# A change to a kernel

A Trainium2 kernel in Tile. Each change is traced through the code before it is run; then its result is given, and at the end why.

## The inputs

From the reference program:

~~~python
D_MODEL = 2048
BATCH = 1
SEQ = 256
DEPTH = 1
ATTN_WIDTH = D_MODEL // 2
HEAD_DIM = 64
N_DIFF_HEADS = ATTN_WIDTH // (2 * HEAD_DIM)
SSM_WIDTH = D_MODEL // 2
SSM_GROUP = 16
N_SSM_GROUPS = SSM_WIDTH // SSM_GROUP
SSM_STATE = 64
D_FF = -(-8 * D_MODEL // (3 * 256)) * 256
IN_COLS = 3 * ATTN_WIDTH + SSM_WIDTH + 2 * D_MODEL
Q_BLOCK = 128
EPS = 1e-6
DT_MIN = 1e-3
DT_MAX = 1e-1
NEG_INF = -1e30
kernel_name = "hybrid_diffattn_s5_gated_block"
_first_inputs = setup_inputs
_narrow_inputs = setup_inputs
~~~

The reference program's inputs, by name, type and shape:

~~~text
x: float32 [1, 256, 2048]
w_in: float32 [1, 2048, 8192]
lambda_q1: float32 [1, 64]
lambda_k1: float32 [1, 64]
lambda_q2: float32 [1, 64]
lambda_k2: float32 [1, 64]
subln_w: float32 [1, 128]
ssm_a_re: float32 [1, 64, 64]
ssm_a_im: float32 [1, 64, 64]
ssm_log_dt: float32 [1, 64]
ssm_b_re: float32 [1, 64, 64, 16]
ssm_b_im: float32 [1, 64, 64, 16]
ssm_c_re: float32 [1, 64, 16, 64]
ssm_c_im: float32 [1, 64, 16, 64]
ssm_d: float32 [1, 64, 16]
w_glu: float32 [1, 1024, 1024]
b_glu: float32 [1, 1024]
w_attn_branch: float32 [1, 1024, 2048]
w_ssm_branch: float32 [1, 1024, 2048]
w_out: float32 [1, 2048, 2048]
norm_mix_pre: float32 [1, 2048]
norm_mix_post: float32 [1, 2048]
w_ffn_gate: float32 [1, 2048, 5632]
w_ffn_up: float32 [1, 2048, 5632]
w_ffn_down: float32 [1, 5632, 2048]
norm_ffn_pre: float32 [1, 2048]
norm_ffn_post: float32 [1, 2048]
~~~

## The kernel

This version passes the check below. Parts that the changes do not touch are left out, as marked.

~~~python
import math
from contextlib import ExitStack
import concourse.bass as bass
import concourse.tile as tile
from concourse import mybir
from concourse.masks import make_identity
from concourse._compat import with_exitstack
F32 = mybir.dt.float32
F32R = mybir.dt.float32r
BF16 = mybir.dt.bfloat16
I32 = mybir.dt.int32
AF = mybir.ActivationFunctionType
ALU = mybir.AluOpType
AX = mybir.AxisListType
PSUM = bass.MemoryType.PSUM
P = 128
S = 256
DM = 2048
DFF = 5632
NH = 8
NG = 8
EPS = 1e-6
LAM_INIT = 0.8 - 0.6 * math.exp(0.0)
SIDE = 1.4
class InOrder:
    def __init__(self, tc, engine, pin):
        self.tc, self.engine, self.pin = tc, engine, pin
    def __getattr__(self, name):
        f = getattr(self.engine, name)
        def call(*a, **kw):
            ins = f(*a, **kw)
            return self.tc.keep_in_program_order(ins) if self.pin[0] else ins
        return call
class Block:
    def __init__(self, name, nk, load, lhs, evac, order=None, pre=None, post=None,
                 budget=0.0, alloc=None, mm=None, ensure=None, before=None):
        self.name, self.nk, self.load, self.lhs, self.evac = name, nk, load, lhs, evac
        self.order, self.pre, self.post, self.budget = order, pre, post, budget
        self.alloc, self.mm, self.ensure = alloc, mm, ensure
        self.before = before or {}
        self.sets, self.pairs = None, {}
def bank_order(nk, head=1, tail=2):
    steps = []
    banks = [(t, c) for t in range(2) for c in range(2)]
    if head:
        steps.append([(k, t, c) for t, c in banks for k in range(head)])
    for k in range(head, nk - tail):
        steps.append([(k, t, c) for t, c in banks])
    if tail:
        steps.append([(k, t, c) for t, c in banks for k in range(nk - tail, nk)])
    return steps
def token_order(nk, head=0, tail=0):
    steps = []
    if head:
        for t in range(2):
            for k in range(head):
                steps.append([(k, t, c) for c in range(2)])
    else:
        steps.append([(0, t, c) for t in range(2) for c in range(2)])
        head = 1
    for k in range(head, nk - tail):
        steps.append([(k, t, c) for t in range(2) for c in range(2)])
    for t in range(2):
        if tail:
            for c in range(2):
                steps.append([(k, t, c) for k in range(nk - tail, nk)])
    return steps
@with_exitstack
def hybrid_block_kernel(
    ctx: ExitStack,
    tc: tile.TileContext,
    x, w_in, lambda_q1, lambda_k1, lambda_q2, lambda_k2, subln_w,
    ssm_a_re, ssm_a_im, ssm_log_dt, ssm_b_re, ssm_b_im, ssm_c_re, ssm_c_im, ssm_d,
    w_glu, b_glu, w_attn_branch, w_ssm_branch, w_out, norm_mix_pre, norm_mix_post,
    w_ffn_gate, w_ffn_up, w_ffn_down, norm_ffn_pre, norm_ffn_post, out,
):
    nc = tc.nc
    pin = [True]
    V, A, T = (InOrder(tc, e, pin) for e in (nc.vector, nc.scalar, nc.tensor))
    G = nc.gpsimd
    dram = ctx.enter_context(tc.tile_pool(name="dram", bufs=1, space=bass.MemoryType.DRAM))
    stack_u = dram.tile([NG, 2, 3, 32, 2, S], F32, name="stack_u")
    stack_b = dram.tile([NG, 2, 3, 32, 2, 2, P], F32, name="stack_b")
    x, out = x[0], out[0]
    w_in, w_glu, w_wa, w_ws, w_out = w_in[0], w_glu[0], w_attn_branch[0], w_ssm_branch[0], w_out[0]
    w_g, w_u, w_d = w_ffn_gate[0], w_ffn_up[0], w_ffn_down[0]
    const = ctx.enter_context(tc.tile_pool(name="const", bufs=1))
    tpool = ctx.enter_context(tc.tile_pool(name="tpool", bufs=2))
    b8 = ctx.enter_context(tc.tile_pool(name="b8", bufs=6))
    acc_pool = ctx.enter_context(tc.tile_pool(name="acc", bufs=4, space=PSUM))
    side_pool = ctx.enter_context(tc.tile_pool(name="side", bufs=2, space=PSUM))
    ring = ctx.enter_context(tc.tile_pool(name="ring", bufs=1))
    gap = ctx.enter_context(tc.tile_pool(name="gap", bufs=1))
    phase = ctx.enter_context(ExitStack())
    mixp = phase.enter_context(tc.tile_pool(name="mixp", bufs=1))
    late = {}
    uid = [0]
    def nm(s):
        uid[0] += 1
        return f"{s}_{uid[0]}"
    def side():
        return side_pool.tile([P, 512], F32, tag="side", name=nm("side"))
    def side2():
        return side_pool.tile([P, 2, 512], F32, tag="side2", name=nm("side2"), bufs=1)
    cyc = dict(n=0, t=None)
    def side4():
        cyc["n"] += 1
        if cyc["n"] % 4 == 3:
            cyc["t"] = side2()
        return side() if cyc["n"] % 4 in (1, 2) else cyc["t"][:, 1 if cyc["n"] % 4 == 0 else 0, :]
    def big8(dtype=F32, shape=(P, 2048)):
        return b8.tile(list(shape), dtype, tag="b8", name=nm("b8"))
    def small(shape, tag, dtype=F32, bufs=1, pool=None):
        return (pool or mixp).tile(list(shape), dtype, tag=tag, name=nm(tag), bufs=bufs)
    class Scratch:
        def __init__(self, pieces):
            self.t = pieces
            self.at = [0] * len(pieces)
            self.tags = {}
        def tile(self, shape, dtype=F32, tag=None, name=None, bufs=1):
            n = 1
            for d in shape[1:]:
                n *= d
            key = (tag, n)
            if tag is None or key not in self.tags:
                i = next(i for i, a in enumerate(self.at) if a + n <= self.t[i].shape[1])
                self.tags[key] = (i, self.at[i])
                self.at[i] += n
            i, a = self.tags[key]
            v = self.t[i][:shape[0], a:a + n]
            if len(shape) == 3:
                v = v.rearrange("p (a b) -> p a b", a=shape[1])
            return v
    ga = gap.tile([P, 2, 2, 1024], F32, name="ga")
    flat = []
    state = dict(loaded=0, split=0, cap=None, pair=False)
    sums = ga[:, 0].rearrange("p a b -> p (a b)")
    raws, his, los = {}, {}, {}
    def do_load(i):
        blk, k = flat[i]
        if blk.sets:
            kind, kk = blk.sets[k]
            if kind == "D":
                r = ring.tile([P, 1, 1024], F32, tag="raw", name=nm("raw"), bufs=4)
                blk.load(kk, r)
                raws[i] = r[:, 0, :]
            elif kk not in blk.pairs:
                pair = [ga[:, 1, a, :].unsqueeze(1) for a in range(2)]
                for a, r in enumerate(pair):
                    blk.load(kk + a, r)
                blk.pairs[kk] = [r[:, 0, :] for r in pair]
                state["pair"] = True
            return 1
        if late.get("ffn") and i % 8 in (4, 6) and (blk.name != "down" or k >= 8):
            r = big8(shape=(P, 2, 1024))
            blk.load(k, r)
            raws[i], raws[i + 1] = r[:, 0, :], r[:, 1, :]
            return 2
        r = ring.tile([P, 1, 1024], F32, tag="raw", name=nm("raw"), bufs=4)
        blk.load(k, r)
        raws[i] = r[:, 0, :]
        return 1
    def do_split(i):
        blk, k = flat[i]
        if late and i % 5 >= 3:
            h = late["pool"].tile([P, 1024], F32R, tag="hi", name=nm("hi"), bufs=2)
            l = late["pool"].tile([P, 1024], F32R, tag="lo", name=nm("lo"), bufs=2)
        else:
            h = ring.tile([P, 1024], F32R, tag="hi", name=nm("hi"), bufs=3)
            l = ring.tile([P, 1024], F32R, tag="lo", name=nm("lo"), bufs=3)
        if i == 0:
            first_split(h, l, raws.pop(0))
            his[i], los[i] = h, l
            return
        if blk.ensure:
            blk.ensure(k)
        if blk.sets and blk.sets[k][0] != "D":
            kind, kk = blk.sets[k]
            r1, r2 = blk.pairs[kk]
            raw = dict(R2=r2, B1=r1[:, 0:512], T13=sums[:, 0:1024], T24=sums[:, 1024:2048])[kind]
        else:
            raw = raws.pop(i)
        his[i], los[i] = h, l
        h, l = h[:, 0:raw.shape[1]], l[:, 0:raw.shape[1]]
        A.copy(h, raw)
        V.tensor_tensor(l, raw, h.bitcast(F32), op=ALU.subtract)
        if blk.sets and blk.sets[k][0] == "B1":
            do_sums()
            state["pair"] = False
    def do_sums():
        pair = ga[:, 1].rearrange("p a (c n) -> p a c n", c=2)
        b21, b22 = pair[:, 1, 0], pair[:, 1, 1]
        t1, t3, t2, t4 = (sums[:, 512 * n:512 * n + 512] for n in range(4))
        V.tensor_tensor(sums[:, 0:1024].rearrange("p (a n) -> p a n", a=2), pair[:, :, 1], pair[:, 0], op=ALU.subtract)
        V.tensor_tensor(t2, b22, t1, op=ALU.subtract)
        V.tensor_tensor(t4, b21, t2, op=ALU.subtract)
    def ensure(i):
        ahead = min(i + (4 if late else 2 if i else 1), len(flat) - 1)
        hi_i = ahead if state["cap"] is None else min(ahead, state["cap"])
        last = min(ahead + (8 if late.get("ffn") else 4), len(flat) - 1)
        def loads():
            while state["loaded"] <= last:
                blk, k = flat[state["loaded"]]
                if blk.sets and blk.sets[k][0] == "R2" and state["pair"]:
                    break
                state["loaded"] += do_load(state["loaded"])
        loads()
        while state["split"] <= hi_i:
            do_split(state["split"])
            state["split"] += 1
            loads()
    def cap(blk, n, start=False):
        state["cap"] = None if n is None else blk.base + n
        if start:
            pin[0] = True
    def unpin():
        pin[0] = False
    tasks = []
    def pump(budget):
        was, pin[0] = pin[0], False
        while budget > 0 and tasks:
            try:
                r = next(tasks[0][1])
                if r == "switch":
                    tasks.append(tasks.pop(0))
                else:
                    budget -= r
            except StopIteration:
                tasks.pop(0)
        pin[0] = was
        return budget
    carry = [0.0]
    def drain(name):
        while any(n == name for n, _ in tasks):
            try:
                if next(tasks[0][1]) == "switch":
                    tasks.append(tasks.pop(0))
            except StopIteration:
                tasks.pop(0)
    def run_block(blk, base):
        if blk.pre:
            blk.pre()
        accs = blk.alloc() if blk.alloc else {
            (t, c): acc_pool.tile([P, 512], F32, tag="acc", name=nm("acc"))
            for t in range(2) for c in range(2)}
        seen = {}
        total = {}
        for st in blk.order:
            for m in st:
                key = blk.akey(m) if hasattr(blk, "akey") else (m[1], m[2])
                total[key] = total.get(key, 0) + 1
        queued = []
        for n_st, st in enumerate(blk.order):
            if n_st in blk.before:
                blk.before[n_st]()
            ensure(base + max(m[0] for m in st))
            for m in st:
                k, t, c = m
                key = blk.akey(m) if hasattr(blk, "akey") else (t, c)
                n = seen.get(key, 0)
                seen[key] = n + 1
                first, last = n == 0, n + 1 == total[key]
                h, l = his[base + k], los[base + k]
                if base == 0 and k < 3:
                    queued.append((accs[key], blk.lhs(k, t), h, l, slice(c * 512, c * 512 + 512), first, k))
                elif blk.mm:
                    blk.mm(m, accs, h, l, first, last)
                else:
                    xh, xl = blk.lhs(k, t)
                    ps = accs[key]
                    cs = slice(c * 512, c * 512 + 512)
                    T.matmul(ps, xh, h[:, cs], start=first, stop=False)
                    T.matmul(ps, xh, l[:, cs], start=False, stop=False)
                    T.matmul(ps, xl, h[:, cs], start=False, stop=last)
                if last:
                    blk.evac(key, accs)
            queued.sort(key=lambda q: (q[6], q[4].start))
            for n in range(3):
                for ps, x2, h, l, cs, first, _ in queued:
                    T.matmul(ps, x2[n // 2], (l if n == 1 else h)[:, cs], start=first and n == 0, stop=False)
            if base == 0 and st[0][0] == 1:
                pin[0] = False
            queued.clear()
            carry[0] += blk.budget * len(st) / 4.0
            carry[0] = min(pump(carry[0]), blk.budget) if tasks else 0.0
        for k in range(blk.nk):
            his.pop(base + k, None)
            los.pop(base + k, None)
        if blk.post:
            blk.post()
    def load_std(w, col):
        def f(k, r):
            nc.sync.dma_start(
                r, w[k * P:(k + r.shape[1]) * P, col:col + 1024].rearrange("(a p) c -> p a c", p=P))
        return f
    ident = const.tile([P, P], F32, name="ident")
    make_identity(nc, ident)
    identb = const.tile([P, P], BF16, name="identb")
    maskb = const.tile([P, P], BF16, name="maskb")
    half = const.tile([P, 4], F32, name="half")
    V.memset(half, -0.5)
    def transpose(dst, src, rows=P):
        T.transpose(dst, src, ident[:rows, :rows])
    xT_h = tpool.tile([P, 16, S], F32R, tag="T16", name="xT_h")
    xT_l = tpool.tile([P, 16, S], F32R, tag="T16", name="xT_l")
    xn = [big8(), big8()]
    wrow = const.tile([16, P], F32, name="wrow")
    A.dma_start(wrow, norm_mix_pre[0].rearrange("(a p) -> a p", p=P))
    prow = const.tile([96, P], F32, name="prow")
    r0 = 0
    rows = []
    for ap, n in ((norm_ffn_pre[0].rearrange("(a p) -> a p", p=P), 16),
                  (b_glu[0].rearrange("(a p) -> a p", p=P), 8),
                  (ssm_d[0].rearrange("(a g) h -> a (g h)", g=8), 8),
                  (ssm_a_re[0].rearrange("(a g) p -> a (g p)", g=2), 32),
                  (ssm_a_im[0].rearrange("(a g) p -> a (g p)", g=2), 32)):
        rows.append((ap, r0, n))
        r0 += n
    def load_x(cb):
        for t in range(2):
            nc.sync.dma_start(xn[t][:, cb * 512:cb * 512 + 512],
                              x[t * P:(t + 1) * P, cb * 512:cb * 512 + 512])
    def load_x0(cc):
        for t in range(2):
            nc.sync.dma_start(xn[t][:, cc:cc + 256], x[t * P:(t + 1) * P, cc:cc + 256])
    load_x0(0)
    A.activation(const.tile([P, 1], F32, name="pretab"), half[:, :1], AF.Identity)
    warm = big8(BF16, (P, P))
    V.memset(warm, 0.0)
    def warm_up(n):
        for _ in range(n):
            T.matmul(wps[:, :P], warm, warm, start=True, stop=True)
    wps = side()
    warm_up(20)
    wmix = const.tile([P, 16], F32, name="wmix")
    ps = side()
    transpose(ps[:, :16], wrow, 16)
    V.tensor_copy(wmix, ps[:, :16])
    par = const.tile([P, 96], F32, name="par")
    wffn, bglu, dT, are, aim = (par[:, a:b] for a, b in ((0, 16), (16, 24), (24, 32), (32, 64), (64, 96)))
    ssx = const.tile([P, 2, 4], F32, name="ssx")
    def x_transposes(kk):
        ps = side4()
        for j in range(2):
            for t in range(2):
                k = 2 * kk + j
                transpose(ps[:, j * S + t * P:j * S + t * P + P], xn[t][:, k * P:(k + 1) * P])
        return ps
    def x_hi(k, ps):
        c = k % 2 * S
        A.activation(xT_h[:, k, :], ps[:, c:c + S], AF.Identity, scale=wmix[:, k:k + 1])
    def x_lo(k, ps):
        c = k % 2 * S
        V.scalar_tensor_tensor(xT_l[:, k, :], ps[:, c:c + S], wmix[:, k:k + 1],
                               xT_h[:, k, :].bitcast(F32), op0=ALU.mult, op1=ALU.subtract)
    def x_piece(kk):
        ps = x_transposes(kk)
        for k in (2 * kk, 2 * kk + 1):
            x_hi(k, ps)
            x_lo(k, ps)
    def make_rstd(ss, n, tag, inv):
        ms = const.tile([P, n], F32, name=nm(tag + "m"))
        V.tensor_scalar(ms, ss, inv, EPS, op0=ALU.mult, op1=ALU.add)
        r = const.tile([P, n], F32, name=nm(tag))
        G.tensor_tensor(r, ms, half[:, :n], op=ALU.pow)
        return r
    hold = {}
    def x_norm(i):
        if 0 <= i < 8:
            t, cb = i % 2, i // 2
            tc.keep_in_program_order(A.activation(
                small([P, 512], "prob", bufs=2), xn[t][:, cb * 512:cb * 512 + 512], AF.Square,
                accum_out=ssx[:, t, cb:cb + 1]))
        if i == 7:
            tot = const.tile([P, 2], F32, name="ssxt")
            V.tensor_reduce(tot, ssx, axis=AX.X, op=ALU.add)
            hold["rstd"] = make_rstd(tot, 2, "rstdx", 1.0 / DM)
    def dve_exp(dst, src, n, pool):
        M = 12582912.0 + 127.0
        t = {k: pool.tile([P, n], F32, tag=f"ex{k}", name=nm("ex")) for k in "xkrp"}
        V.tensor_scalar(t["x"], src, -87.0, 89.0, op0=ALU.max, op1=ALU.min)
        V.tensor_scalar(t["k"], t["x"], 1.4426950408889634, M, op0=ALU.mult, op1=ALU.add)
        V.tensor_scalar(t["p"], t["k"], M, None, op0=ALU.subtract)
        V.scalar_tensor_tensor(t["r"], t["p"], -0.693359375, t["x"], op0=ALU.mult, op1=ALU.add)
        V.scalar_tensor_tensor(t["r"], t["p"], 2.12194440e-4, t["r"], op0=ALU.mult, op1=ALU.add)
        V.tensor_scalar(t["p"], t["r"], 1.0 / 5040, None, op0=ALU.mult)
        for c in (1.0 / 720, 1.0 / 120, 1.0 / 24, 1.0 / 6, 0.5, 1.0):
            V.scalar_tensor_tensor(t["p"], t["p"], c, t["r"], op0=ALU.add, op1=ALU.mult)
        V.tensor_scalar(t["k"].bitcast(I32), t["k"].bitcast(I32), 23, None, op0=ALU.logical_shift_left)
        V.scalar_tensor_tensor(dst, t["p"], 1.0, t["k"], op0=ALU.add, op1=ALU.mult)
    def dve_sincos(s_out, c_out, th, n, pool):
        M = 12582912.0
        t = {k: pool.tile([P, n], F32, tag=f"sc{k}", name=nm("sc")) for k in "qnzsca"}
        q, nn, z, s, c, a = (t[k] for k in "qnzsca")
        V.tensor_scalar(q, th, 2.0 / math.pi, M, op0=ALU.mult, op1=ALU.add)
        V.tensor_scalar(nn, q, M, None, op0=ALU.subtract)
        hp = math.pi / 2
        import struct
        def trunc(v, bits):
            f = struct.unpack("<I", struct.pack("<f", v))[0]
            f &= ~((1 << (24 - bits)) - 1)
            return struct.unpack("<f", struct.pack("<I", f))[0]
        p1 = trunc(hp, 11)
        p2 = trunc(hp - p1, 11)
# ... lines 405 to 435 left out
    def prep():
# ... lines 437 to 440 left out
        fl = lambda t_: t_.rearrange("p a b -> p (a b)")
        pp = Scratch([ga.rearrange("p a b c -> p (a b c)"), fl(small([P, 4, S], "sre")), fl(small([P, 4, S], "sim"))])
        braw = [big8(shape=(32, 2048)) for _ in range(2)]
        for ap, r, n in rows:
            G.dma_start(prow[r:r + n, :], ap)
        for t_, ap in zip(braw, (ssm_b_re, ssm_b_im)):
            G.dma_start(t_, ap[0].rearrange("(a g) p h -> a (g p h)", g=2))
        cn = [mixp.tile([P, NG, 64], F32, name=nm("cn")) for _ in range(2)]
        for t_, ap in zip(cn, (ssm_c_re, ssm_c_im)):
            G.dma_start(t_, ap[0].rearrange("(a g) h p -> (g h) a p", g=8))
        ldt = pp.tile([32, 2], F32, name="ldt")
        G.dma_start(ldt, ssm_log_dt[0].rearrange("(a g) -> a g", g=2))
        lamv = pp.tile([P, 4, 64], F32, name="lamv")
        for j, ap in enumerate((lambda_q1, lambda_k1, lambda_q2, lambda_k2)):
            G.dma_start(lamv[:, j, :], ap.broadcast_to([P, 64]))
        subw = const.tile([P, P], F32, name="subw")
# ... lines 457 to 461 left out
        ldx = pp.tile([32, 2, 64], F32, name="ldx")
        V.tensor_copy(ldx, ldt.unsqueeze(2).broadcast_to([32, 2, 64]))
        ps = side()
        transpose(ps[:, :32], ldx.rearrange("a g p -> a (g p)"), 32)
        e_in = pp.tile([P, 34], F32, name="e_in")
        V.tensor_copy(e_in[:, 0:32], ps[:, :32])
        lm = pp.tile([P, 2, 64], F32, name="lm")
        V.tensor_tensor(lm, lamv[:, 0:4:2, :], lamv[:, 1:4:2, :], op=ALU.mult)
        V.tensor_reduce(e_in[:, 32:34], lm, axis=AX.X, op=ALU.add)
        e1 = pp.tile([P, 34], F32, name="e1")
        dve_exp(e1, e_in, 34, pp)
        yield 2.0
        nlam = const.tile([P, 1], F32, name="nlam")
# ... lines 475 to 480 left out
        adt = pp.tile([P, 32], F32, name="adt")
        V.tensor_tensor(adt, are, dt, op=ALU.mult)
        rr = mixp.tile([P, 32], F32, name="rr")
# ... lines 484 to 486 left out
        th = pp.tile([P, 8, 32], F32, name="th")
# ... lines 488 to 491 left out
        sn = pp.tile([P, 8, 32], F32, name="sn")
        cs = pp.tile([P, 8, 32], F32, name="cs")
        fl = lambda t_: t_.rearrange("p a b -> p (a b)")
        yield from dve_sincos(fl(sn), fl(cs), fl(th), 256, pp)
        w = [pp.tile([P, 32], F32, name=nm("cw")) for _ in range(6)]
# ... lines 497 to 521 left out
        bb = [mixp.tile([P, 32, 16], F32, name=nm("bb")) for _ in range(2)]
        bc = lambda c_: c_.unsqueeze(1).broadcast_to([P, 16, 32])
        tmp = [pp.tile([P, 16, 32], F32, name=nm("bt")) for _ in range(2)]
        for o, (c0, c1, op) in enumerate(((cre, cim, ALU.subtract), (cim, cre, ALU.add))):
            V.tensor_tensor(tmp[0], bps[0], bc(c0), op=ALU.mult)
            V.tensor_tensor(tmp[1], bps[1], bc(c1), op=ALU.mult)
# ... lines 528 to 530 left out
        for base, levels in ((0, 4), (4, 3)):
            c_ = mixp.tile([P, 32, 1 << levels], F32, name=nm("tabc"))
            s_ = mixp.tile([P, 32, 1 << levels], F32, name=nm("tabs"))
# ... lines 534 to 539 left out
            t1 = pp.tile([P, 32, 8], F32, tag="tt1", name=nm("tt1"))
            t2 = pp.tile([P, 32, 8], F32, tag="tt2", name=nm("tt2"))
            for l in range(levels):
                n = 1 << l
                pc = cs[:, base + l, :].unsqueeze(2).broadcast_to([P, 32, n])
                ps_ = sn[:, base + l, :].unsqueeze(2).broadcast_to([P, 32, n])
                G.tensor_tensor(t1[:, :, :n], c_[:, :, :n], pc, op=ALU.mult)
                G.tensor_tensor(t2[:, :, :n], s_[:, :, :n], ps_, op=ALU.mult)
# ... lines 548 to 553 left out
        hold.update(bb=bb, tabs=tabs, cn=cn)
        blkB, blkC = [], []
        for i in range(2):
            blkB.append([mixp.tile([P, 4, 32], F32, name=nm("blkB")) for _ in range(2)])
            blkC.append([mixp.tile([P, 4, 32], F32, name=nm("blkC")) for _ in range(2)])
            for t_ in blkB[i] + blkC[i]:
                G.memset(t_, 0.0)
        hold.update(blkC=blkC)
        yield 0.1
        bh, bl = (ga[:, i, :, :].rearrange("p a (c o q) -> p (a c) o q", c=4, o=2) for i in range(2))
        for gg in range(NG // 2):
            ps = side()
# ... lines 566 to 576 left out
            yield 0.7
        for n, t_ in enumerate((bh, bh, bl)):
            for j in range(4):
                nc.sync.dma_start(stack_b[:, j // 2, n, :, j % 2].rearrange("g q o n -> q g o n"), t_[32 * j:32 * j + 32])
                yield 0.2
    def table(hh):
# ... lines 583 to 587 left out
        up = lambda t_: t_[:, :, P:S].rearrange("p j (a b) -> p j a b", b=16)
        lo = lambda t_: t_[:, sl, :].unsqueeze(2).broadcast_to([P, 2, 8, 16])
        hi = lambda t_: t_[:, sl, :].unsqueeze(3).broadcast_to([P, 2, 8, 16])
        G.tensor_tensor(up(tcs), hi(ca), lo(cb), op=ALU.mult)
        G.tensor_tensor(t2, hi(sa), lo(sb), op=ALU.mult)
# ... lines 593 to 597 left out
    def mirror(tcs, tss):
        A.copy(tcs[:, :, 0:P], tcs[:, :, S - 1:P - 1:-1])
        A.mul(tss[:, :, 0:P], tss[:, :, S - 1:P - 1:-1], -1.0)
    def u_parts():
        un = hold["u"]
        uT = big8(shape=(P, 8, S))
        hold["yT"] = uT
        uh, ul = big8(shape=(P, 8, S)), big8(shape=(P, 8, S))
        for kk in range(4):
            ps = side()
            for j in range(2):
                for t in range(2):
                    k = 2 * kk + j
                    transpose(ps[:, j * S + t * P:j * S + t * P + P],
                              un[:, t * 1024 + k * P:t * 1024 + (k + 1) * P])
            ks = slice(2 * kk, 2 * kk + 2)
            fl = lambda t_: t_[:, ks, :].rearrange("p a b -> p (a b)")
            A.copy(fl(uT), ps)
            A.copy(fl(uh).bitcast(F32R), ps)
            V.tensor_tensor(fl(ul), ps, fl(uh), op=ALU.subtract)
            yield 0.6
        for n, t_ in enumerate((uh, ul, uh)):
            for j in range(4):
                nc.sync.dma_start(stack_u[:, j // 2, n, :, j % 2].rearrange("g q n -> q g n"), t_[32 * j:32 * j + 32])
                yield 0.3
    def ssm():
# ... lines 624 to 626 left out
        def finish(g, bC, sre, sim):
            yp = side()
            for o, st in enumerate((sre, sim)):
                for j in range(4):
                    T.matmul(yp[32 * j:32 * j + 32, :S], bC[o][:, j, :], st[:, j, :],
                             start=(o == 0), stop=(o == 1), skip_group_check=True)
            V.scalar_tensor_tensor(uT[:, g, :], uT[:, g, :], dT[:, g:g + 1], yp[:, :S],
                                   op0=ALU.mult, op1=ALU.add)
        def group(g):
            cn, bC = hold["cn"], hold["blkC"][g % 2]
            ps = side()
            for o in range(2):
                cd = small([P, 2, 64], "cdup")
                A.copy(cd, cn[o][:, g, :].unsqueeze(1).broadcast_to([P, 2, 64]))
                transpose(ps[:, o * P:(o + 1) * P], cd.rearrange("p a b -> p (a b)"))
            for o in range(2):
# ... lines 643 to 648 left out
        def fetch(hh):
            g, hf = hh // 2, hh % 2
            got = []
            for st, tag in ((stack_u, "us"), (stack_b, "bs")):
                raw = small([96, 2, S], tag + "f", bufs=1)
                nc.sync.dma_start(raw, st[g, hf].rearrange("s q j n -> (s q) j n" if tag == "us" else "s q j o n -> (s q) j (o n)"))
                t_ = small([96, 2, S], tag, F32R)
                A.copy(t_, raw)
                got.append(t_)
            hold["stack"] = got
        def bu_mm(hf):
            us, bs = hold.pop("stack")
            bu = side2()
            for o in range(2):
                for jj in range(2):
                    T.matmul(bu[:, jj, o * S:(o + 1) * S], bs[:, jj, o * P:(o + 1) * P], us[:, jj, :],
                             start=(o == 0), stop=True, skip_group_check=True)
            return bu
        pend = None
# ... lines 668 to 672 left out
        for hh in range(2 * NG):
# ... lines 674 to 678 left out
            if hh + 1 < 2 * NG:
                nxt = table(hh + 1)
            if hf == 1 and g + 1 < NG:
                yield from group(g + 1)
            tA, tB, tC, tD = (small([P, 2, S], "ss" + n) for n in "ABCD")
# ... lines 684 to 724 left out
        finish(*pend)
        y1h, y1l = big8(F32R, (P, 8, S)), big8(F32R, (P, 8, S))
        hold["y1"] = (y1h, y1l)
        yield 0.4
# ... lines 729 to 731 left out
        tc.keep_in_program_order(A.activation(const.tile([P, 1], F32, name="presig"), half[:, :1], AF.Sigmoid))
# ... lines 733 to 736 left out
    def attn():
        q, k, v = hold["q"], hold["k"], hold["v"]
        yh = big8(F32R, (P, 8, S))
        yl = big8(F32R, (P, 8, S))
        hold["ya"] = (yh, yl)
        live = {}
        def s_qk(h):
            ps = side()
            for i, src in enumerate((q, k)):
                for t in range(2):
                    transpose(ps[:, i * S + t * P:i * S + t * P + P],
                              src[:, t * 1024 + h * P:t * 1024 + (h + 1) * P])
            qk = small([P, 2, S], "qk")
            A.copy(qk.rearrange("p a b -> p (a b)"), ps)
            live["qk", h] = qk
            yield 0.1
        off = (0, 256)
        def s_soft(h):
# ... lines 755 to 757 left out
            for t in range(2):
                n = (t + 1) * P
                for c in range(2):
                    cr = slice(64 * c, 64 * c + 64)
                    T.matmul(sc[t][:, c, :], qk[cr, 0, t * P:(t + 1) * P], qk[cr, 1, 0:n],
                             start=(t == 0), stop=False, skip_group_check=True)
            for t in range(2):
                for c in range(2):
                    T.matmul(sc[t][:, c, t * P:t * P + P], identb, maskb,
                             start=False, stop=(t == 1), skip_group_check=True)
            mx = small([P, 2, 2], "mx", bufs=2)
            for t in range(2):
# ... lines 770 to 784 left out
        def s_a(h):
            p_, sm = live["p", h], live.pop(("sm", h))
            rs = small([P, 2, 2], "rs", bufs=2)
            V.reciprocal(rs, sm)
            V.tensor_tensor(rs[:, :, 1], rs[:, :, 1], hold["nlam"].broadcast_to([P, 2]), op=ALU.mult)
            for t in range(2):
                n = (t + 1) * P
                p0, p1 = (p_[:, off[t] + c * n:off[t] + (c + 1) * n] for c in range(2))
                A.activation(p1, p1, AF.Copy, scale=rs[:, t, 1:2])
                V.scalar_tensor_tensor(p0, p0, rs[:, t, 0:1], p1, op0=ALU.mult, op1=ALU.add)
            yield 0.9
        def s_at(h):
            p_ = live.pop(("p", h))
            ps = side()
            for i, (t, kt) in enumerate(((0, 0), (1, 0), (1, 1))):
                transpose(ps[:, i * P:(i + 1) * P], p_[:, off[t] + kt * P:off[t] + (kt + 1) * P])
            aT = small([P, 384], "aT", bufs=2)
            A.copy(aT, ps[:, :384])
            live["aT", h] = aT
            yield 0.1
        def s_pv(h):
            aT = live.pop(("aT", h))
            ps = side()
            vv = lambda kt: v[:, kt * 1024 + h * P:kt * 1024 + (h + 1) * P]
            T.matmul(ps[:, 0:P], aT[:, 0:P], vv(0), start=True, stop=False, skip_group_check=True)
            T.matmul(ps[:, P:2 * P], aT[:, P:2 * P], vv(0), start=False, stop=False, skip_group_check=True)
            T.matmul(ps[:, P:2 * P], aT[:, 2 * P:3 * P], vv(1), start=False, stop=True, skip_group_check=True)
            ss = small([P, 2], "oss", bufs=2)
            o = small([P, 2, P], "o", bufs=2)
# ... lines 814 to 822 left out
        def s_o(h):
            o, ro = live["o", h]
            for t in range(2):
                V.scalar_tensor_tensor(o[:, t, :], o[:, t, :], ro[:, t:t + 1], hold["subw"],
                                       op0=ALU.mult, op1=ALU.mult)
            yield 0.4
        def s_out(h):
            o, _ = live.pop(("o", h))
            ps = side()
            for t in range(2):
                transpose(ps[:, t * P:(t + 1) * P], o[:, t, :])
            A.copy(yh[:, h, :], ps[:, :S])
            V.tensor_tensor(yl[:, h, :], ps[:, :S], yh[:, h, :].bitcast(F32), op=ALU.subtract)
            yield 0.4
# ... lines 837 to 841 left out
    def lhs_of(th, tl):
        def f(k, t):
            return th[:, k, t * P:(t + 1) * P], tl[:, k, t * P:(t + 1) * P]
        return f
    eng = [0]
    def scaled_copy(dst, src, sc):
        eng[0] += 1
        if eng[0] % 4:
            A.activation(dst, src, AF.Copy, scale=sc)
        else:
            V.tensor_scalar(dst, src, sc, None, op0=ALU.mult)
    def proj_evac(name):
        def f(key, accs):
            t, c = key
            if name not in hold:
                hold[name] = big8()
            scaled_copy(hold[name][:, t * 1024 + c * 512:t * 1024 + c * 512 + 512], accs[key],
                        hold["rstd"][:, t:t + 1])
        return f
    lx = lhs_of(xT_h, xT_l)
    blocks = []
    def add(*a, **kw):
        b = Block(*a, **kw)
        if b.order is None:
            b.order = bank_order(b.nk)
        blocks.append(b)
        return b
    def first_split(h, l, raw):
        ps = x_transposes(0)
        warm_up(8)
        lo, hi = slice(0, 512), slice(512, 1024)
        V.tensor_copy(h[:, lo], raw[:, lo])
        x_hi(0, ps)
        A.copy(h[:, hi], raw[:, hi])
        for cs in (lo, hi):
            V.tensor_tensor(l[:, cs], raw[:, cs], h[:, cs].bitcast(F32), op=ALU.subtract)
        x_lo(0, ps)
        x_hi(1, ps)
        x_lo(1, ps)
    xdone = [1]
    def x_ensure(k):
        while xdone[0] <= min(k // 2, 7):
            x_piece(xdone[0])
            xdone[0] += 1
        x_norm(k - 8)
    def first_load(k, r):
        if k == 0:
            for c in (0, 512):
                nc.sync.dma_start(r[:, 0, c:c + 512], w_in[0:P, 3072 + c:3584 + c])
            load_x0(256)
            return
        load_std(w_in, 3072)(k, r)
        if k in (1, 3, 6):
            load_x((1, 3, 6).index(k) + 1)
    tasks.append(("prep", prep()))
    add("ssm", 16, first_load, lx, proj_evac("u"), budget=1.2, ensure=x_ensure)
    def post_u():
        tasks.insert(0, ("u", u_parts()))
        tasks.append(("s5", ssm()))
# ... lines 901 to 904 left out
    def post_v():
        tasks.append(("attn", attn()))
        hold["switch"] = True
    blocks[-1].post = post_v
    def ga_evac(half_):
        def f(key, accs):
            t, c = key
            scaled_copy(ga[:, t, half_, c * 512:c * 512 + 512], accs[key], hold["rstd"][:, t:t + 1])
        return f
    for hf in range(2):
        add(f"ga{hf}", 16, load_std(w_in, 4096 + 1024 * hf), lx, ga_evac(hf), budget=SIDE)
    def wa_pre():
        drain("attn")
        for t in range(2):
            for hf in range(2):
                A.activation(ga[:, t, hf, :], ga[:, t, hf, :], AF.Sigmoid)
    def lya(k, t):
        yh, yl = hold["ya"]
        return yh[:, k, t * P:(t + 1) * P], yl[:, k, t * P:(t + 1) * P]
    def wa_evac(hf):
        def f(key, accs):
            t, c = key
            d = ga[:, t, hf, c * 512:c * 512 + 512]
            V.tensor_tensor(d, accs[key], d, op=ALU.mult)
        return f
# ... lines 930 to 932 left out
    def gs_evac(half_):
        def f(key, accs):
            t, c = key
            if ("gs", half_) not in hold:
                hold[("gs", half_)] = big8()
            scaled_copy(hold[("gs", half_)][:, t * 1024 + c * 512:t * 1024 + c * 512 + 512], accs[key],
                        hold["rstd"][:, t:t + 1])
        return f
    for hf in range(2):
        add(f"gs{hf}", 16, load_std(w_in, 6144 + 1024 * hf), lx, gs_evac(hf), budget=SIDE)
    def gs_sigmoid(hf):
        for c in (0, 1024):
            g = hold[("gs", hf)][:, c:c + 1024]
            A.activation(g, g, AF.Sigmoid)
    def glu_pre():
        drain("s5")
        phase.close()
        late["pool"] = phase.enter_context(tc.tile_pool(name="late", bufs=1))
        hold["hT"] = late["pool"].tile([P, 44, S], F32, name="hT")
        hold["y2"] = (big8(F32R, (P, 8, S)), big8(F32R, (P, 8, S)))
    def glu_alloc():
        return [acc_pool.tile([P, 512], F32, tag="acc", name=nm("acc")) for _ in range(4)]
    def glu_mm(m, accs, h, l, first, last):
        k, mt, _ = m
        y1h, y1l = hold["y1"]
        ps = accs[mt // 2][:, (mt % 2) * S:(mt % 2) * S + S]
        ws = slice(mt * P, (mt + 1) * P)
        T.matmul(ps, h[:, ws], y1h[:, k, :], start=(first and mt % 2 == 0), stop=False, skip_group_check=True)
        T.matmul(ps, h[:, ws], y1l[:, k, :], start=False, stop=False, skip_group_check=True)
        T.matmul(ps, l[:, ws], y1h[:, k, :], start=False, stop=last, skip_group_check=True)
    def glu_evac(key, accs):
        mt = key[0]
        if mt % 2 == 0:
            return
        ks = slice(mt - 1, mt + 1)
        sg = hold["hT"][:, ks, :]
        for m in (0, 1):
            A.activation(sg[:, m, :], accs[mt // 2][:, m * S:m * S + S], AF.Sigmoid,
# ... lines 971 to 975 left out
    add("glu", 8, load_std(w_glu, 0), None, glu_evac, mm=glu_mm, alloc=glu_alloc, pre=glu_pre,
        order=[[(k, mt, 0) for mt in range(8)] for k in range(6)]
        + [[(k, mt, 0) for mt in (2 * b, 2 * b + 1) for k in (6, 7)] for b in range(4)], budget=0.6,
        before={2: lambda: gs_sigmoid(0), 4: lambda: gs_sigmoid(1), 6: lambda: cap(glu, 10, True)})
    glu = blocks[-1]
    def ly2(k, t):
        yh, yl = hold["y2"]
        return yh[:, k, t * P:(t + 1) * P], yl[:, k, t * P:(t + 1) * P]
    def ws_evac(hf):
        def f(key, accs):
            t, c = key
            g = hold[("gs", hf)][:, t * 1024 + c * 512:t * 1024 + c * 512 + 512]
            d = ga[:, t, hf, c * 512:c * 512 + 512]
            V.tensor_tensor(g, accs[key], g, op=ALU.mult)
            V.tensor_tensor(d, d, g, op=ALU.add)
        return f
    mT = {}
    def m_transpose(hf):
        if not mT:
            mT["h"] = tpool.tile([P, 16, S], F32R, tag="T16", name="mT_h")
            mT["l"] = tpool.tile([P, 16, S], F32R, tag="T16", name="mT_l")
        for kk in range(4):
            ps = side4()
            for j in range(2):
                for t in range(2):
                    cc = (2 * kk + j) * P
                    transpose(ps[:, j * S + t * P:j * S + t * P + P], ga[:, t, hf, cc:cc + P])
            k0 = hf * 8 + 2 * kk
            A.copy(mT["h"][:, k0:k0 + 2, :].rearrange("p a b -> p (a b)"), ps)
            V.tensor_tensor(mT["l"][:, k0:k0 + 2, :].rearrange("p a b -> p (a b)"), ps,
# ... lines 1006 to 1008 left out
    def ws_post(hf):
        def f():
            tasks.append((f"mt{hf}", m_transpose(hf)))
        return f
# ... lines 1013 to 1015 left out
    def lm(k, t):
        return mT["h"][:, k, t * P:(t + 1) * P], mT["l"][:, k, t * P:(t + 1) * P]
    ssm_ = const.tile([P, 2, 4], F32, name="ssm_")
    ssh = const.tile([P, 2, 4], F32, name="ssh")
    hx = []
    wpost = []
    def wo_pre():
        drain("mt0")
        drain("mt1")
        w_ = big8()
        A.dma_start(w_, norm_mix_post.broadcast_to([P, DM]))
        wpost.append(w_)
        for t in range(2):
            h_ = big8()
            A.dma_start(h_, x[t * P:(t + 1) * P, :])
            hx.append(h_)
        hold["mix"] = [big8(), big8()]
        hold["sc"] = big8()
    def wo_square(key, accs, hf):
        t, c = key
        A.activation(hold["sc"][:, 1536:2048], accs[key], AF.Square, accum_out=ssm_[:, t, 2 * hf + c:2 * hf + c + 1])
    def wo_scale(key, accs, hf):
        t, c = key
        cs = slice(hf * 1024 + c * 512, hf * 1024 + c * 512 + 512)
        V.tensor_tensor(hold["mix"][t][:, cs], accs[key], wpost[0][:, cs], op=ALU.mult)
    def wo_evac(hf):
        def f(key, accs):
            if hf == 1 and key == (1, 1):
                def rest():
                    wo_scale((1, 0), accs, 1)
                    wo_square(key, accs, 1)
                    norm_h(1)
# ... lines 1048 to 1051 left out
            wo_square(key, accs, hf)
            if hf == 1 and key[1] == 1:
                norm_h(0)
            if (hf, key) != (1, (1, 0)):
                wo_scale(key, accs, hf)
            if hf == 1 and key[1] == 1:
                h_add(0, 0)
        return f
# ... lines 1060 to 1062 left out
    def norm_h(t):
        tot = const.tile([P, 1], F32, name=nm("mtot"))
        V.tensor_reduce(tot, ssm_[:, t, :], axis=AX.X, op=ALU.add)
        rm[t] = make_rstd(tot, 1, "rstdm", 1.0 / DM)
        if not zT:
            zT["h"] = tpool.tile([P, 16, S], F32R, tag="T16", name="zT_h")
            zT["l"] = tpool.tile([P, 16, S], F32R, tag="T16", name="zT_l")
    def h_add(t, cb):
        cs = slice(cb * 512, cb * 512 + 512)
        V.scalar_tensor_tensor(hx[t][:, cs], hold["mix"][t][:, cs], rm[t], hx[t][:, cs],
                               op0=ALU.mult, op1=ALU.add)
    def zf(t):
        return ga[:, t].rearrange("p a (k n) -> p (a k) n", n=P)
    def sums_of(k, i, n, part):
        if k == 10:
            return hold["cd"][part][:, (6, 7, 14, 15)[i]:(6, 7, 14, 15)[i] + n]
        return hold["cs"][part][:, i:i + n, k // 8]
    def combos(cb):
        if cb == 0:
            cs = big8(F32R, (P, 2, 4, 2, P))
            hold["cs"], hold["cd"] = (cs[:, 0], cs[:, 1]), [big8(F32R, (P, 16, P)) for _ in range(2)]
        z0, z1 = zf(0), zf(1)
        n = 2 if cb else 4
# ... lines 1086 to 1100 left out
    def h_transpose(t, cb):
        ps = side4()
        for j in range(4):
            k = 4 * cb + j
            transpose(ps[:, j * P:(j + 1) * P], hx[t][:, k * P:(k + 1) * P])
        z = zf(t)[:, 4 * cb:4 * cb + 4, :]
        V.tensor_tensor(z, ps.rearrange("p (a b) -> p a b", a=4),
                        wffn[:, 4 * cb:4 * cb + 4].unsqueeze(2).broadcast_to([P, 4, P]), op=ALU.mult)
        zs[t, cb] = z
    def h_split(t, cb, between=None):
        z = zs[t, cb]
        hi, lo = (zT[n][:, 4 * cb:4 * cb + 4, t * P:(t + 1) * P] for n in "hl")
        def split(a, b):
            A.copy(hi[:, a:b, :], z[:, a:b, :])
            V.tensor_tensor(lo[:, a:b, :], z[:, a:b, :], hi[:, a:b, :].bitcast(F32), op=ALU.subtract)
# ... lines 1116 to 1122 left out
    def h_piece(t, cb):
        h_transpose(t, cb)
        h_split(t, cb)
    def h_square(t, cb):
        tc.keep_in_program_order(A.activation(
            hold["sc"][:, 1536:2048], hx[t][:, cb * 512:cb * 512 + 512], AF.Square,
            accum_out=ssh[:, t, cb:cb + 1]))
    def norm2():
        tot = const.tile([P, 2], F32, name="ssht")
        V.tensor_reduce(tot, ssh, axis=AX.X, op=ALU.add)
        hold["rstd2"] = make_rstd(tot, 2, "rstdh", 1.0 / DM)
        late["ffn"] = True
    add("wo0", 16, load_std(w_out, 0), lm, wo_evac(0), budget=0.6, pre=wo_pre)
    add("wo1", 16, load_std(w_out, 1024), lm, wo_evac(1), budget=0.6,
        order=token_order(16, tail=3)[:-2] + [[(13, 1, 0), (13, 1, 1)], [(14, 1, 0), (15, 1, 0)],
                                              [(14, 1, 1), (15, 1, 1)]],
        before={12: lambda: cap(wo1, 17, True), 13: lambda: cap(wo1, 17, True), 16: lambda: cap(wo1, 18), 17: lambda: h_transpose(0, 0)})
    wo1 = blocks[-1]
    def lz(k, t):
        return zT["h"][:, k, t * P:(t + 1) * P], zT["l"][:, k, t * P:(t + 1) * P]
    def load_ffn(b):
        def f(k, r):
            for w, c0 in ((w_g, 0), (w_u, 512)):
                nc.sync.dma_start(r[:, :, c0:c0 + 512],
                                  w[k * P:(k + r.shape[1]) * P, b * 512:(b + 1) * 512].rearrange("(a p) c -> p a c", p=P))
        return f
    hid = {}
    wpost2 = []
    def ffn_evac(b):
        def f(key, accs):
            t, c = key
            if c == 0:
                return
            sg = hold["sc"][:, t * 512:t * 512 + 512]
            A.activation(sg, accs[(t, 0)], AF.Silu, scale=hold["rstd2"][:, t:t + 1])
            V.scalar_tensor_tensor(sg, accs[(t, 1)], hold["rstd2"][:, t:t + 1], sg,
                                   op0=ALU.mult, op1=ALU.mult)
            hid[(b, t)] = sg
            if t == 1:
                tasks.append((f"hid{b}", hid_t(b)))
        return f
    def hid_t(b):
        for t in range(2):
            ps = side()
            sg = hid.pop((b, t))
            for j in range(4):
                transpose(ps[:, j * P:(j + 1) * P], sg[:, j * P:(j + 1) * P])
            A.copy(hold["hT"][:, 4 * b:4 * b + 4, t * P:(t + 1) * P], ps.rearrange("p (j q) -> p j q", j=4))
            yield 0.5
    NB = DFF // 512
    add("ffn0", 16, load_ffn(0), lz, ffn_evac(0), budget=0.6)
    blocks[-1].order = token_order(16, head=4)[:8] + bank_order(16)[4:]
    ffn0 = blocks[-1]
    quad = lambda k: [(kind, k) for kind in ("R2", "B1", "T13", "T24")]
    plain = lambda *ks: [("D", k) for k in ks]
    SETS = (plain(0, 1, 2, 3) + quad(6) + plain(4, 5) + quad(10) + plain(8, 9) + quad(14)
            + plain(12, 13))
    USES = dict(D=(("P4", 0), ("P5", 1), ("P2", 0), ("P3", 1)), R2=(("P2", 0), ("P3", 1)), B1=(("P1", 0),),
                T13=(("P7", 1), ("P5", 0)), T24=(("P6", 0), ("P4", 1)))
    def s_mm(m, accs, h, l, first, last):
# ... lines 1183 to 1193 left out
        ps, sl = accs[key], slice(c * 512, c * 512 + 512)
        T.matmul(ps, xh, h[:, sl], start=first, stop=False)
        T.matmul(ps, xh, l[:, sl], start=False, stop=False)
        T.matmul(ps, xl, h[:, sl], start=False, stop=last)
    def s_alloc(b):
        def f():
            wide = side2()
            acc = lambda: acc_pool.tile([P, 512], F32, tag="acc", name=nm("acc"))
# ... lines 1202 to 1212 left out
    def s_evac(b):
# ... lines 1214 to 1216 left out
            def gated(t, g, u):
                A.activation(g, g, AF.Silu, scale=hold["rstd2"][:, t:t + 1])
                V.scalar_tensor_tensor(g, u, hold["rstd2"][:, t:t + 1], g, op0=ALU.mult, op1=ALU.mult)
                hid[(b, t)] = g
# ... lines 1221 to 1237 left out
        return f
    every = [[(n, key, c) for key, c in USES[kind]] for n, (kind, _) in enumerate(SETS)]
    s_order = [st[:3] for st in every[:3]] + [[st[3] for st in every[:3]]] + every[3:-2]
    s_order.append([st[i] for i in range(4) for st in every[-2:]])
    for b in range(1, NB):
        add(f"ffn{b}", len(SETS), load_ffn(b), None, s_evac(b), budget=0.6, mm=s_mm, alloc=s_alloc(b), order=s_order)
        blocks[-1].sets = SETS
        blocks[-1].akey = lambda m: m[1]
    def steps(*fs):
        def f():
            for g, *a in fs:
                g(*a)
        return f
    ffn0.before = {
        0: steps((cap, wo1, 19)), 3: steps((h_piece, 1, 0)),
        4: steps((cap, wo1, 20), (h_add, 0, 1)),
        5: steps((cap, wo1, 21), (h_add, 1, 1), (h_piece, 0, 1)),
        6: steps((cap, wo1, 22), (h_add, 0, 2)),
        7: steps((cap, wo1, 23), (h_piece, 1, 1), (h_add, 1, 2)),
# ... lines 1257 to 1265 left out
    def down_ensure(ci):
        if ci % 2:
            return
        k = ci // 2
        hh = small([P, S], "hTh", F32R, bufs=3, pool=late["pool"])
        hl = small([P, S], "hTl", F32R, bufs=3, pool=late["pool"])
        A.copy(hh, hold["hT"][:, k, :])
        V.tensor_tensor(hl, hold["hT"][:, k, :], hh.bitcast(F32), op=ALU.subtract)
        hs[k] = (hh, hl)
    def ldn(ci, t):
        hh, hl = hs[ci // 2]
        return hh[:, t * P:(t + 1) * P], hl[:, t * P:(t + 1) * P]
    def load_dn(ci, r):
        k, c0, n = ci // 2, ci % 2 * 1024, r.shape[1]
        nc.sync.dma_start(r.rearrange("p a c -> p (a c)"), w_d[k * P:(k + 1) * P, c0:c0 + 1024 * n])
    def dn_alloc():
        d = {}
        wide = side2()
        for t in range(2):
            for c in range(4):
                if c < 2:
                    d[(t, c)] = acc_pool.tile([P, 512], F32, tag="acc", name=nm("acc"))
                else:
                    d[(t, c)] = side() if t == 1 else wide[:, c - 2, :]
        return d
    ssf = const.tile([P, 2, 4], F32, name="ssf")
    def dn_evac(key, accs):
        t, c = key
        if key == (0, 0):
            hold["f"] = [tpool.tile([P, DM], F32, tag="T16", name=nm("f")) for _ in range(2)]
            pin[0] = True
        if key == (0, 2):
            return
# ... lines 1299 to 1301 left out
        if c == 3:
            tot = const.tile([P, 1], F32, name=nm("ftot"))
# ... lines 1304 to 1317 left out
    def dn_finish(t, c0, n, eng=None):
        f, r, cs = hold["f"][t], hold["rf", t], slice(c0, c0 + n)
        if eng:
            A.activation(f[:, cs], f[:, cs], AF.Copy, scale=r)
            eng.tensor_tensor(hx[t][:, cs], f[:, cs], hx[t][:, cs], op=ALU.add)
        else:
            V.scalar_tensor_tensor(hx[t][:, cs], f[:, cs], r, hx[t][:, cs], op0=ALU.mult, op1=ALU.add)
        nc.sync.dma_start(out[t * P:(t + 1) * P, cs], hx[t][:, cs])
# ... lines 1326 to 1333 left out
    def dn_pre():
        for b in range(NB):
            drain(f"hid{b}")
    def dn_weights():
        w_ = big8()
        A.dma_start(w_, norm_ffn_post.broadcast_to([P, DM]))
        wpost2.append(w_)
# ... lines 1341 to 1349 left out
_INS = ['x', 'w_in', 'lambda_q1', 'lambda_k1', 'lambda_q2', 'lambda_k2', 'subln_w',
# ... lines 1351 to 1353 left out
_OUTS = [((1, 256, 2048), 'float32')]
def kernel(**inputs):
# ... lines 1356 to 1359 left out
    from concourse.bass_utils import run_bass_kernel_spmd as _run
    nc = _bacc.Bacc("TRN2", target_bir_lowering=False, num_devices=1)
    arrays, args = {}, []
    for name in _INS:
        a = _np.ascontiguousarray(inputs[name])
        arrays[f"in_{name}_dram"] = a
        args.append(nc.dram_tensor(f"in_{name}_dram", a.shape, _mybir.dt.from_np(a.dtype), kind="ExternalInput").ap())
    for i, (shape, dtype) in enumerate(_OUTS):
        dt = _mybir.dt.from_np(_np.dtype(dtype))
        args.append(nc.dram_tensor(f"out_{i}_dram", shape, dt, kind="ExternalOutput").ap())
    with _tile.TileContext(nc, schedule_with_timeline_sim=True) as tc:
        hybrid_block_kernel(tc, *args)
    r = _run(nc, [arrays], core_ids=[0])
# ... lines 1373 to 1375 left out
~~~

## The check

Each version is built for the chip and then run in the instruction-level simulator with its race detector on. The run must end, and the outputs must be finite and agree with the reference within bounds. A version can fail by a data race, a semaphore race, a deadlock, NaN or inf, wrong values, a read of memory that it has not written, or a refusal by the build. The simulator fills memory that was never written with NaN and refuses most reads of bytes that still belong to an earlier tile. Tile gives a tile its slot at its first write; tiles of one tag take their slots in the order in which the code first writes them, while other ready work may be reordered; a deadlock over slots is found when the kernel is built.

## Change 1, to the kernel above

~~~diff
--- before.py
+++ after.py
@@ -136,6 +136,8 @@
     state = dict(loaded=0, split=0, cap=None, pair=False)
     sums = ga[:, 0].rearrange("p a b -> p (a b)")
     raws, his, los = {}, {}, {}
+    def own(blk, k):
+        return k == 10 and blk.name != f"ffn{NB - 1}"
     def do_load(i):
         blk, k = flat[i]
         if blk.sets:
@@ -145,11 +147,11 @@
                 blk.load(kk, r)
                 raws[i] = r[:, 0, :]
             elif kk not in blk.pairs:
-                pair = [ga[:, 1, a, :].unsqueeze(1) for a in range(2)]
-                for a, r in enumerate(pair):
-                    blk.load(kk + a, r)
-                blk.pairs[kk] = [r[:, 0, :] for r in pair]
-                state["pair"] = True
+                both = hold["hT"][:, 36:44].rearrange("p (a k) s -> p a (k s)", a=2) if own(blk, kk) else ga[:, 1]
+                for a in range(2):
+                    blk.load(kk + a, both[:, a, :].unsqueeze(1))
+                blk.pairs[kk] = (both[:, 0, :], both[:, 1, :], both)
+                state["pair"] = state["pair"] or not own(blk, kk)
             return 1
         if late.get("ffn") and i % 8 in (4, 6) and (blk.name != "down" or k >= 8):
             r = big8(shape=(P, 2, 1024))
@@ -176,7 +178,7 @@
             blk.ensure(k)
         if blk.sets and blk.sets[k][0] != "D":
             kind, kk = blk.sets[k]
-            r1, r2 = blk.pairs[kk]
+            r1, r2, both = blk.pairs[kk]
             raw = dict(R2=r2, B1=r1[:, 0:512], T13=sums[:, 0:1024], T24=sums[:, 1024:2048])[kind]
         else:
             raw = raws.pop(i)
@@ -185,10 +187,10 @@
         A.copy(h, raw)
         V.tensor_tensor(l, raw, h.bitcast(F32), op=ALU.subtract)
         if blk.sets and blk.sets[k][0] == "B1":
-            do_sums()
-            state["pair"] = False
-    def do_sums():
-        pair = ga[:, 1].rearrange("p a (c n) -> p a c n", c=2)
+            do_sums(both)
+            state["pair"] = state["pair"] and own(blk, kk)
+    def do_sums(both):
+        pair = both.rearrange("p a (c n) -> p a c n", c=2)
         b21, b22 = pair[:, 1, 0], pair[:, 1, 1]
         t1, t3, t2, t4 = (sums[:, 512 * n:512 * n + 512] for n in range(4))
         V.tensor_tensor(sums[:, 0:1024].rearrange("p (a n) -> p a n", a=2), pair[:, :, 1], pair[:, 0], op=ALU.subtract)
@@ -201,7 +203,7 @@
         def loads():
             while state["loaded"] <= last:
                 blk, k = flat[state["loaded"]]
-                if blk.sets and blk.sets[k][0] == "R2" and state["pair"]:
+                if blk.sets and blk.sets[k][0] == "R2" and state["pair"] and not own(blk, blk.sets[k][1]):
                     break
                 state["loaded"] += do_load(state["loaded"])
         loads()
~~~

### Trace

1. Hunks in order.
 - Hunk 1 adds `own(blk, k)`, true for `k == 10` in any block but `ffn10` (`NB = 5632 // 512 = 11`).
 - Hunk 2 (`do_load`): for an owned quad, the pair target moves from `ga[:, 1]` to `hold["hT"][:, 36:44]` viewed as [P, 2, 1024]. `blk.pairs[kk]` becomes a 3-tuple, and `state["pair"]` is raised only for a pair in `ga`.
 - Hunk 3 (`do_split`): unpacks three values.
 - Hunk 4: `do_sums` takes `both`; the flag is cleared at a B1 split only when the quad is not owned.
 - Hunk 5 (`loads`): the break at R2 is skipped for owned quads.
 - No pool, tag, PSUM bank or tile is added.

2. Names. `own` reads `NB`, which the kernel function assigns after `own` is defined, and `do_load` reads `hold`, also assigned later. Both are closure variables, and the sets path runs only when the blocks run, after `add(f"ffn{b}", ...)` has used `NB`. In `do_split`, `kk` and `both` are bound in the branch `blk.sets[k][0] != "D"`, and the B1 test implies that branch. Closed.

3. Shapes. `hT` is `[P, 44, S]` F32 with S = 256. The slice 36:44 is [P, 8, 256]; `"p (a k) s -> p a (k s)"` with a=2 gives k=4 and rows of 4·256 = 1024, contiguous because the step of k is 256. That is the shape of `ga[:, 1]`, [P, 2, 1024]. `both[:, a, :].unsqueeze(1)` is [P, 1, 1024], which `load_ffn` fills as `r[:, :, 0:512]` and `r[:, :, 512:1024]` with `r.shape[1]` = 1. All 2048 elements per partition are written by four DMAs. `r1[:, 0:512]`, `r2` and `pair[:, :, 1]` then have their former shapes and dtype. The operands are SBUF fp32 for DMA, ScalarE and VectorE, partitions in dim 0 only, so the Trainium skill's SBUF page rule on partitions is kept. Closed.

4. Does anyone else own `hT` columns 36:44 at that time? The writers printed are:
 - `glu_evac` through `sg = hold["hT"][:, ks, :]`, with `ks` up to 8 (mt 0..7), so columns 0:8;
 - `hid_t(b)`, `hold["hT"][:, 4 * b:4 * b + 4, ...]`: b=0 writes 0:4, b=8 writes 32:36, b=9 writes 36:40, b=10 writes 40:44.

 Only b=9 and b=10 touch the borrowed bytes. `glu_evac` and `s_evac` have left-out lines, which are not guessed at.

5. The last borrower is `ffn9`. Its R2, B1 and sums reads are emitted in `do_split` at positions 10 and 11 of its 22 (4+4+2+4+2+4+2 = 22). `hid_t(9)` becomes a task only from an evacuation of `ffn9`, the evacuation step being in left-out lines for `s_evac`; `hid` needs the finished accumulators of that block. So the writes to 36:40 come after those reads in program order, and Tile records the write-after-read. `ffn10` has `own` false and loads its quad 10 into `ga`, so nothing overwrites `hid_t(9)`'s result afterwards. `hid_t(10)` writes 40:44 later still. Had the name test been off by one, `ffn10`'s weights in 36:40 could be overwritten by `hid_t(9)`; `blk.name != f"ffn{NB - 1}"` excludes exactly `ffn10`.

6. The reader: `down_ensure` reads `hT[:, k, :]` for k up to 43. While `ffn10` runs, splits reach at most 4 items ahead, down items 0..3, so k = 0 and 1, far from 36. The rest follow `dn_pre`, which drains every `hid{b}`. Columns 36:44 then hold hidden values rather than weights.

7. Can the next block reload 36:44 before the previous owned pair is consumed? The R2 break is gone for owned quads, so the flag no longer protects this. Block-relative positions: owned R2 at 10, B1 at 11; the next block's R2 at 10 + 22 = 32. `last = ahead + 8` with `ahead = i + 4`, so position 32 is loaded at i = 20 or later, in the call where `split` has run up to near 24 or, on the first `loads()`, at least to the previous call's i + 4, about 23. Both exceed 11. The reads are therefore already emitted, and Tile makes the DMA wait for them. Closed for every b from 1 to 9.

8. The `ga` flag by hand, within `ffn1`.
 - Quad 6 at 4..7: load raises it to True.
 - Quad 10 R2 at 10: no break; `state["pair"] or not own` leaves True as True.
 - B1 of quad 6 at 5: `True and own(…, 6)` gives False.
 - Quad 14 R2 at 16: loads only with the flag False, so after position 5 has split; then True.
 - B1 of quad 10 at 11: `state["pair"] and True` keeps True if quad 14 has already loaded, which is needed.
 - B1 of quad 14 at 17: False.
 - Next block's quad 6 R2 at 26: breaks until 17 has split.

 In `ffn10`, quad 10 is not owned, so it breaks and clears as before. Could quad 10 loading ahead of quad 6's B1 split mix their data? Each tuple carries its own `both`, and `do_sums(both)` reads that one. Closed.

9. `sums` remains one buffer in `ga[:, 0]`. Quad 14's B1 at 17 splits after quad 10's T24 at 13; splits are strictly in index order, so T13 and T24 are read before the overwrite. Unchanged by the diff.

10. Do earlier loads close a slot cycle? Raw D tiles share four slots of tag "raw". An owned load takes no slot, and letting it pass lets later D loads be emitted sooner: for instance positions 14, 15 while 8, 9 are unsplit. A fifth raw load waits for the split of the D item four D's back, an earlier position. Of the loads, split m needs only load m and, for quads, the earlier pair loads; the queue position of load m lies behind loads whose waits end at splits before m. Every edge points to an earlier item, and the `hT` waits point to earlier emissions too. Even a conservative overlap test on `hT` against `hid_t(0..8)` points backward. No cycle appears.

11. `ffn1` start: the first owned load is at flat position 16 + 10 after `ffn0`'s start. `hT` has already had its slot since `glu_evac`, and the late pool is still open. The combos data in `ga` is not touched by the new target, and quad 6's load time is governed by the same condition as before. Never-written bytes are not read, because the pair DMAs cover all 2048 elements.

12. Weighing. The riskiest new access is the DMA into `hT[:, 36:44]`, against `hid_t(9)` and against the next block's reload; the exclusion of `ffn10` and the 22-item spacing against a 12-item window close it. The flag arithmetic keeps `ga` single-owner. What stays unseen is only whether left-out lines use those columns. The forecast is that the version passes.

Verdict before the run: it passes the check (chance of passing: 91 in 100).

### Result

The version passed the check.

## Why change 1 passed

A near version deadlocked:

~~~text
DeadlockException: Deadlock detected!
Tile b8_1214_6383 (needed by I-6384, InstDMACopy from kernel.py::1146) is waiting for a slot of tag 'b8' of pool 'b8' (bufs=6); all of that tag's slots are held by b8_1042_5353, b8_1043_5355, b8_1046_5359, b8_1187_6181, b8_1188_6182, b8_1189_6183.
Tile hTh_1876_10018 (needed by I-10020, InstTensorCopy from kernel.py::31) is waiting for a slot of tag 'hTh' of pool 'late' (bufs=3); all of that tag's slots are held by hTh_1845_9884, hTh_1852_9912, hTh_1868_9978.
[cut]
~~~

From that version to this one:

~~~diff
--- before.py
+++ after.py
@@ -137,4 +137,6 @@
     sums = ga[:, 0].rearrange("p a b -> p (a b)")
     raws, his, los = {}, {}, {}
+    def own(blk, k):
+        return k == 10 and blk.name != f"ffn{NB - 1}"
     def do_load(i):
         blk, k = flat[i]
@@ -146,9 +148,9 @@
                 raws[i] = r[:, 0, :]
             elif kk not in blk.pairs:
-                both = big8(shape=(P, 2, 1024)) if kk == 10 else ga[:, 1]
+                both = hold["hT"][:, 36:44].rearrange("p (a k) s -> p a (k s)", a=2) if own(blk, kk) else ga[:, 1]
                 for a in range(2):
                     blk.load(kk + a, both[:, a, :].unsqueeze(1))
                 blk.pairs[kk] = (both[:, 0, :], both[:, 1, :], both)
-                state["pair"] = state["pair"] or kk != 10
+                state["pair"] = state["pair"] or not own(blk, kk)
             return 1
         if late.get("ffn") and i % 8 in (4, 6) and (blk.name != "down" or k >= 8):
@@ -187,5 +189,5 @@
         if blk.sets and blk.sets[k][0] == "B1":
             do_sums(both)
-            state["pair"] = state["pair"] and kk == 10
+            state["pair"] = state["pair"] and own(blk, kk)
     def do_sums(both):
         pair = both.rearrange("p a (c n) -> p a c n", c=2)
@@ -202,5 +204,5 @@
             while state["loaded"] <= last:
                 blk, k = flat[state["loaded"]]
-                if blk.sets and blk.sets[k][0] == "R2" and state["pair"] and blk.sets[k][1] != 10:
+                if blk.sets and blk.sets[k][0] == "R2" and state["pair"] and not own(blk, blk.sets[k][1]):
                     break
                 state["loaded"] += do_load(state["loaded"])
~~~

The riskiest point is the memory that receives quad 10's pair. In the near version it came from `big8(shape=(P, 2, 1024))`, and the build stopped: `b8_1214_6383` found all six slots of `b8` held. The holders' numbers fit the printed `big8()` order (likely): `wo_pre` makes `wpost`, two `hx`, two `mix` and `sc`, so 1042, 1043 and 1046 are `hx` and `sc`. The run 1187 to 1189 fits `hold["cs"]` and the two `hold["cd"]` in `combos`. The activations in `cs` and `cd` likely serve every later set block (the lines of `s_mm` that would read them are left out), so a new `b8` tile waits for a slot that only later work frees. The `hTh` line is likely the same stall, further on.

This version takes no slot: `hold["hT"][:, 36:44]` is part of a tile that is already live. Those columns receive hidden values only from `hid_t(9)` (36:40) and `hid_t(10)` (40:44). `blk.name != f"ffn{NB - 1}"` sends `ffn10`'s quad to `ga[:, 1]`, so `hid_t(9)` does not overwrite its weights. `ffn9`'s pair is split at positions 10 and 11 of 22, before that block's evacuation; Tile orders the writes behind those reads. The slot rule comes from the message; the column bounds come from the code.

On a chip. No chip run of this version is shown, and a pass in the simulator leaves that open.

The trace in hindsight. Steps 4, 5 and 7 decided it: the columns' owners, the exclusion of `ffn10`, and a next-block load at position 32 against a B1 split at 11. Step 10 is false in "lets later D loads be emitted sooner: for instance positions 14, 15". With `last = i + 12`, position 14 is first reached at i = 2, and B1 at position 5 has already split at i = 1 (ahead = 5). What loads earlier in `ffn1` to `ffn9` is quad 10, at the end of the block before, and quad 14, at i = 4 and no longer after the B1 split of position 11 at i = 7; neither takes a slot. The step's conclusion of no cycle stands, and the pass settles it. Step 5 rested on left-out lines of `s_evac`, and step 4 left those of `glu_evac` open; the passing run answers both in the simulator.

To carry over. When a load buffer moves into an idle part of a live tile, list each later writer of those columns by block number, and check that the last borrower's reads precede the first of them. When it moves into a shared tag instead, count the slots that long-lived tiles already hold.
